# A change to a kernel

A Trainium2 kernel in Tile. Each change is traced through the code before it is run; then its result is given, and at the end why.

## The inputs

From the reference program:

~~~python
D_MODEL = 1024
BATCH = 1
SEQ = 1024
DEPTH = 2
DEC_BATCH = 8
DEC_SEQ = 8
PAST_LEN = 8192
PAGE_SIZE = 128
N_MIXERS = 2
N_A = (DEPTH + N_MIXERS - 1) // N_MIXERS
N_B = DEPTH // N_MIXERS
N_META = 16
EPS = 1e-6
GDN_HEADS = 8
GDN_DK = 128
GDN_DV = 128
GDN_KEY = GDN_HEADS * GDN_DK
GDN_VAL = GDN_HEADS * GDN_DV
GDN_CONV_CH = 2 * GDN_KEY + GDN_VAL
GDN_PROJ = GDN_CONV_CH + GDN_VAL + 2 * GDN_HEADS
GDN_CONV_W = 4
GDN_CHUNK = 64
POOL_WINDOWS = (2, 4, 8, 16)
POOL_GROUPS = 4
POOL_GW = D_MODEL // POOL_GROUPS
POOL_BUF = max(POOL_WINDOWS) - 1
D_FF = 2816
FFN_CONV_W = 3
kernel_name = 'gdn_pool_convffn_hybrid_step'
_drawn_inputs = setup_inputs
def setup_inputs(seed: int = 0) -> dict:
    key = jax.random.key(seed)
    ks = jax.random.split(key, 22)
    def nrm(k, shape, s):
        return jax.random.normal(k, shape, jnp.float32) * s
    dt = jnp.exp(jax.random.uniform(ks[12], (N_A, GDN_HEADS), jnp.float32,
                                    minval=math.log(1e-3), maxval=math.log(1e-1)))
    return {
        'x_prompt': nrm(ks[0], (BATCH, SEQ, D_MODEL), 1.0),
        'x_sample': nrm(ks[1], (DEC_BATCH, DEC_SEQ, D_MODEL), 1.0),
        'state_gdn_conv': nrm(ks[2], (N_A, DEC_BATCH, GDN_CONV_W - 1, GDN_CONV_CH), 1.0),
        'state_gdn_rec': nrm(ks[3], (N_A, DEC_BATCH, GDN_HEADS, GDN_DK, GDN_DV), GDN_DK ** -0.5),
        'state_pool': nrm(ks[4], (N_B, DEC_BATCH, POOL_BUF, D_MODEL), 1.0),
        'state_ffn_conv': nrm(ks[5], (DEPTH, DEC_BATCH, FFN_CONV_W - 1, 2 * D_FF), 1.0),
        'meta_tokens': nrm(ks[6], (N_META, D_MODEL), 1.0),
        'norm_mix': 1.0 + nrm(ks[7], (DEPTH, D_MODEL), 0.02),
        'norm_ffn': 1.0 + nrm(ks[8], (DEPTH, D_MODEL), 0.02),
        'gdn_w_in': nrm(ks[9], (N_A, D_MODEL, GDN_PROJ), D_MODEL ** -0.5),
        'gdn_conv_w': nrm(ks[10], (N_A, GDN_CONV_W, GDN_CONV_CH), GDN_CONV_W ** -0.5),
        'gdn_A_log': jnp.log(jax.random.uniform(ks[11], (N_A, GDN_HEADS), jnp.float32, minval=1.0, maxval=16.0)),
        'gdn_dt_bias': dt + jnp.log(-jnp.expm1(-dt)),
        'gdn_norm_w': 1.0 + nrm(ks[13], (N_A, GDN_DV), 0.02),
        'gdn_w_out': nrm(ks[14], (N_A, GDN_VAL, D_MODEL), GDN_VAL ** -0.5),
        'pool_w': nrm(ks[15], (N_B, POOL_GROUPS, POOL_GW, POOL_GW), POOL_GW ** -0.5),
        'pool_scale': 1.0 + nrm(ks[16], (N_B, D_MODEL), 0.05),
        'ffn_w_up': nrm(ks[17], (DEPTH, D_MODEL, 2 * D_FF), D_MODEL ** -0.5),
        'ffn_conv_w': nrm(ks[18], (DEPTH, FFN_CONV_W, 2 * D_FF), FFN_CONV_W ** -0.5),
        'ffn_conv_b': nrm(ks[19], (DEPTH, 2 * D_FF), 0.01),
        'ffn_w_down': nrm(ks[20], (DEPTH, D_FF, D_MODEL), D_FF ** -0.5),
        'norm_final': 1.0 + nrm(ks[21], (D_MODEL,), 0.02),
    }
def setup_inputs(seed=0):
    import zlib
    import numpy as np
    out = dict(_drawn_inputs(seed))
    spreads = {}
    factors = {'gdn_norm_w': 12.524,
     'ffn_conv_b': 6.699,
     'norm_final': 20.646,
     'norm_ffn': 2.773,
     'pool_scale': 11.184}
    for name, (base, spread) in spreads.items():
        noise = np.random.default_rng([zlib.crc32(name.encode()), seed]).standard_normal(out[name].shape)
        drawn = base * np.exp(spread * noise) if base else spread * noise
        out[name] = __import__('jax').numpy.asarray(drawn.astype(out[name].dtype))
    for name, factor in factors.items():
        out[name] = (out[name] * factor).astype(out[name].dtype)
    return out
~~~

## The kernel

This version passes the check below. Parts that the changes do not touch are left out, as marked.

~~~python
import heapq
import itertools
from contextlib import ExitStack
import numpy as np
import concourse.bass as bass
import concourse.tile as tile
from concourse import mybir
F32 = mybir.dt.float32
F32R = mybir.dt.float32r
AF = mybir.ActivationFunctionType
ALU = mybir.AluOpType
PSUM = bass.MemoryType.PSUM
DRAM = bass.MemoryType.DRAM
P = 128
D = 1024
KT = 8
N_META = 16
SEQ = 1024
NPR = N_META + SEQ
NSEQ = 8
LS = 8
NSA = NSEQ * LS
NT = NPR + NSA
CH = 368
NCH = 3
PC2 = NPR - 2 * CH
NTP = 1152
NU = 9
H = 8
FF = 2816
NPAIR = 22
NUP = 44
EPS = 1e-6
NEG = -1e30
GROUPS = ((0, 3), (3, 3), (6, 3))
NEWTON = ((0, 3), (3, 3), (6, 2))
GW = 384
PROWS = 10
TAIL0 = 1024
INV = 2.6
NTAIL = N_META + NSA
C_NM0, C_NF0, C_NM1, C_NF1, C_NFIN, C_PSC = 0, 8, 16, 24, 32, 40
C_GCW = 48
C_GNW = 144
C_FCW = 145
C_FCB = C_FCW + 2 * NUP * 3
C_ALOG = C_FCB + 2 * NUP
C_DTB = C_ALOG + 1
NCV = C_DTB + 1
K_ONE, K_PR = 0, 128
NCK = 128 + 64
K_ID, K_MF, K_MT, K_RB = 0, 128, 256, 384
NCM = 384 + 9
class Slots:
    def __init__(self):
        self.t = 0
        self.n = 0
        self.q = []
    def tick(self):
        self.t += 1
        while self.q and self.q[0][0] <= self.t:
            heapq.heappop(self.q)[2]()
    def drain(self):
        while self.q:
            self.t = max(self.t, self.q[0][0])
            heapq.heappop(self.q)[2]()
    def spawn(self, gen, prev=None):
        job = Job(gen, prev)
        def step(at):
            if not job.done:
                d = job.step()
                if d is not None:
                    self.n += 1
                    heapq.heappush(self.q, (at + d, self.n, lambda: step(at + d)))
        step(self.t)
        return job
class Job:
    def __init__(self, gen, prev=None):
        self.gen, self.done, self.prev = gen, False, prev
    def step(self):
        if self.prev and not self.prev.done:
            return 1
        d = next(self.gen, None)
        self.done = d is None
        return d
    def finish(self):
        if self.prev:
            self.prev.finish()
        while not self.done:
            self.step()
class Stream:
    def __init__(self, nc, slots, seq, pool, tag, bufs, stages, delay=8):
        self.nc, self.slots, self.seq = nc, slots, seq
        self.pool, self.tag, self.bufs, self.stages, self.delay = pool, tag, bufs, stages, delay
        self.st, self.parts, self.spare = {}, {}, []
        self.nf = self.ns = self.low = 0
    def need(self, i):
        while self.ns <= i:
            if self.nf == self.ns:
                self._fetch()
            self._prep()
    def prep(self, most=2):
        while most and self.ns < min(self.nf, self.low + self.bufs) \
                and self.slots.t - self.st[self.ns][1] >= self.delay:
            self._prep()
            most -= 1
    def free(self, low):
        self.low = low
        for i in [i for i in self.parts if i < low]:
            del self.parts[i]
        self.fetch()
    def fetch(self, n=0):
        while self.nf < min(self.ns + (n or self.stages), len(self.seq)):
            self._fetch()
    def _prep(self):
        st = self.st.pop(self.ns)[0]
        hi = self.pool.tile([P, 512], F32R, tag=self.tag + "h", name="whi", bufs=self.bufs)
        lo = self.pool.tile([P, 512], F32R, tag=self.tag + "l", name="wlo", bufs=self.bufs)
        self.nc.scalar.copy(hi, st)
        self.nc.gpsimd.tensor_tensor(lo, st, hi.bitcast(F32), op=ALU.subtract)
        self.parts[self.ns] = (hi, lo)
        self.ns += 1
    def _fetch(self):
        st = self.spare.pop() if self.spare else \
            self.pool.tile([P, 512], F32, tag=self.tag + "s", name="wst", bufs=self.stages)
        self.nc.sync.dma_start(out=st, in_=self.seq[self.nf])
        self.st[self.nf] = (st, self.slots.t)
        self.nf += 1
# ... lines 129 to 131 left out
    def deficit(f, x):
        return f[1] * min(1.0, (x - f[2]) / (f[3] - f[2])) - f[4]
# ... lines 134 to 153 left out
def build(nc, tc, I, O, stop=None):
    es = ExitStack()
    V, A, G, T, SY = nc.vector, nc.scalar, nc.gpsimd, nc.tensor, nc.sync
    slots = Slots()
    def pool(name, bufs=1, ctx=es, space=None, side=None):
        kw = {"reuse_waits": "tile", "side": side}
        if space == DRAM:
            kw = {"space": space}
        elif space == PSUM:
            kw = {"space": space, "reuse_waits": "tile"}
        return ctx.enter_context(tc.tile_pool(name=name, bufs=bufs, **kw))
    per = pool("per")
    dr = pool("dr", space=DRAM)
    cv = per.tile([P, NCV], F32, name="cv")
    ck = per.tile([P, NCK], F32, name="ck")
    epsc = per.tile([P, 1], F32, name="epsc")
    V.memset(epsc, EPS)
    onec = per.tile([P, 1], F32, name="onec")
# ... lines 172 to 174 left out
    cm = mixp.tile([P, NCM], F32, name="cm")
    ident = cm[:, K_ID:K_ID + P]
    ones = ck[:, K_ONE:K_ONE + P]
    hhi = hlo = None
    def new_h(ctx):
        nonlocal hhi, hlo
        hp = pool("hp", 1, ctx)
        hhi = hp.tile([P, KT, NT], F32R, name="hhi")
        hlo = hp.tile([P, KT, NT], F32R, name="hlo")
    def col(c):
        return cv[:, c:c + 1]
    def ck_(c):
        return slice(c * CH, (c + 1) * CH)
    def v3(a, t=P):
        return a.rearrange("p (u t) -> p u t", t=t)
    def flat(a):
        return a.rearrange("p u t -> p (u t)")
    table = [None]
    def lnexp():
        if table[0] != "ln":
            A.preload_act_table_set("natural_log_exp_and_others")
        table[0] = "ln"
    def silu(out, in_, f=AF.Silu):
        table[0] = None
        A.activation(out, in_, f)
    def mm3(ps, hi, lo, kts, rhi, rlo, start=True, stop=True, tick=2):
        n = len(kts)
        for j, (w, k) in enumerate(kts):
            ws = slice(w * P, (w + 1) * P)
            T.matmul(ps, hi[:, ws], rhi(k), start=start and j == 0, stop=False)
            T.matmul(ps, hi[:, ws], rlo(k), start=False, stop=False)
            T.matmul(ps, lo[:, ws], rhi(k), start=False, stop=stop and j == n - 1)
            if tick and (j + 1) % tick == 0:
                slots.tick()
    def hview(c):
        return (lambda k: hhi[:, k, ck_(c)]), (lambda k: hlo[:, k, ck_(c)])
    KALL = [(k, k) for k in range(KT)]
    def rstd_steps(xc, tp, psp, tag, out, pace=1):
        acc = tp.tile([P, 2, CH], F32, tag="nac", name="nac")
        sqs = []
        for i in range(4):
            sq = tp.tile([P, 2, CH], F32, tag="nsq", name="nsq")
# ... lines 217 to 221 left out
        yield pace
        V.tensor_tensor(acc[:, 0, :], acc[:, 0, :], acc[:, 1, :], op=ALU.add)
        yield 2 * pace
        ss = psp.tile([P, 512], F32, tag=tag, name="ss")
        T.matmul(ss[:, :CH], ones, acc[:, 0, :], start=True, stop=True)
        yield 1
        r = tp.tile([P, CH], F32, tag="nr", name="nr")
        lnexp()
        A.activation(r, ss[:, :CH], AF.Ln, bias=epsc, scale=1.0 / D)
        A.activation(r, r, AF.Exp, scale=-0.5)
        out.append(r)
        yield pace
    def norm_steps(xc, wcol, c, tp, psp, tag, pace=1, pace2=1):
        out = []
        yield from rstd_steps(xc, tp, psp, tag, out, pace)
        yield from scale_steps(xc, wcol, c, tp, out[0], pace=pace2)
    def scale_steps(xc, wcol, c, tp, r, even=V, odd=G, pace=1):
        s = ck_(c)
        late = None
        for k in range(KT):
            hf = tp.tile([P, CH], F32, tag="nhf", name="nhf")
            V.scalar_tensor_tensor(hf, xc[:, k, :], col(wcol + k), r, op0=ALU.mult, op1=ALU.mult)
            if late:
                late()
            A.copy(hhi[:, k, s], hf)
            def late(k=k, hf=hf):
                (odd if k % 2 else even).tensor_tensor(hlo[:, k, s], hf, hhi[:, k, s].bitcast(F32),
                                                       op=ALU.subtract)
# ... lines 250 to 252 left out
    kd_d = [dr.tile([P, NTP], F32, name=f"kd{h}") for h in range(H)]
    qd_d = [dr.tile([P, NTP], F32, name=f"qd{h}") for h in range(H)]
    vd_d = [dr.tile([P, NTP], F32, name=f"vd{h}") for h in range(H)]
    zd_d = [dr.tile([P, NTP], F32, name=f"zd{h}") for h in range(H)]
    Qd_d = dr.tile([H, P, NTP], F32, name="Qd")
    xb_d = dr.tile([P, 4096], F32, name="xb")
    xt_d = dr.tile([P, 4096], F32, name="xt")
    x8_d = dr.tile([H, P, P], F32, name="x8")
    grow_d = dr.tile([H, NTP], F32, name="grow")
    brow_d = dr.tile([H, NTP], F32, name="brow")
    cols = mixp.tile([P, NU, 3, H], F32, name="cols")
# ... lines 264 to 266 left out
    ab = pool("ab", 1, ea)
    pg = pool("apg", 4, ea, PSUM)
    px = pool("apx", 4, ea, PSUM)
    AHEAD = 4
# ... lines 271 to 278 left out
    cst = ab.tile([P, 24, NSEQ, 3], F32, name="cst")
    tailp = ab.tile([P, 24, 3], F32, name="tailp")
    tails = ab.tile([P, 24, NSEQ, 3], F32, name="tails")
    def conv_chunk(t, c, ps, dst):
        n = CH if c < 2 else PC2
        b = c * CH
        w = [col(C_GCW + 4 * t + j) for j in range(4)]
        rp = ab.tile([P, 3 + CH + 3 * NSEQ], F32, tag="raw", name="raw", bufs=3)
        V.tensor_copy(rp[:, 0:3], tailp[:, t, :]) if c else V.memset(rp[:, 0:3], 0.0)
        A.copy(rp[:, 3:3 + n], ps[:, :n])
        acc = ab.tile([P, CH], F32, tag="acc", name="acc", bufs=3)
        A.activation(acc, ps[:, :CH], AF.Copy, scale=w[3])
        if c == 2:
            rs = v3(rp[:, 3 + n:], 3 + LS)
# ... lines 293 to 295 left out
        for d in (1, 2, 3):
            V.scalar_tensor_tensor(acc[:, :n], rp[:, 3 - d:3 - d + n], w[3 - d], acc[:, :n],
                                   op0=ALU.mult, op1=ALU.add)
        if c == 2:
            as_ = v3(acc[:, n:CH], LS)
            for d in (1, 2, 3):
                V.scalar_tensor_tensor(as_, rs[:, :, 3 - d:3 - d + LS], w[3 - d], as_,
                                       op0=ALU.mult, op1=ALU.add)
            G.tensor_copy(tails[:, t, :, :], rs[:, :, LS:LS + 3])
        silus.append(lambda: silu(dst[:, b:b + CH], acc))
    silus = []
    def flush(n):
        while len(silus) > n:
            silus.pop(0)()
    busy = []
    def l2norm(dst, kind):
        while busy:
            yield 1
        busy.append(dst)
        sq = ab.tile([P, NT], F32, tag="sq", name="sq")
        rr = ab.tile([P, NT], F32, tag="rr", name="rr")
        A.activation(sq, dst[:, :NT], AF.Square)
        yield 10
        lnexp()
        for c in range(NCH):
            ss = px.tile([P, 512], F32, tag="px", name="ss")
            T.matmul(ss[:, :CH], ones, sq[:, ck_(c)], start=True, stop=True)
            A.activation(rr[:, ck_(c)], ss[:, :CH], AF.Ln, bias=epsc)
        A.activation(rr, rr, AF.Exp, scale=-0.5)
        if kind == "q":
            V.scalar_tensor_tensor(dst[:, :NT], dst[:, :NT], float(P) ** -0.5, rr, op0=ALU.mult, op1=ALU.mult)
# ... lines 327 to 330 left out
    def rows_steps(lg):
        a_ = slice(32, 40)
        R = kp.tile([P, NTP], F32, tag="Q", name="R", bufs=2)
        sm = kp.tile([P, NTP], F32, tag="E", name="sm", bufs=2)
        g = kp.tile([P, NTP], F32, tag="E", name="g", bufs=2)
        t1 = kp.tile([P, NTP], F32, tag="Gb", name="t1")[:, :NT]
        t2 = kp.tile([P, NTP], F32, tag="Bb", name="t2")[:, :NT]
        nA = ab.tile([P, 1], F32, name="nA")
        SY.dma_start(out=sm, in_=I["scanm"])
        G.memset(R, 0.0)
        G.memset(g[a_], 0.0)
        silu(R[0:8, :NT], lg[0:8, :NT], AF.Sigmoid)
        A.activation(t1[a_], lg[a_, :NT], AF.Abs, bias=cv[a_, C_DTB:C_DTB + 1])
        A.activation(t2[a_], lg[a_, :NT], AF.Relu, bias=cv[a_, C_DTB:C_DTB + 1])
        lnexp()
        A.activation(nA[a_], cv[a_, C_ALOG:C_ALOG + 1], AF.Exp)
        A.activation(t1[a_], t1[a_], AF.Exp, scale=-1.0)
        A.activation(t1[a_], t1[a_], AF.Ln, bias=onec[a_])
        yield 2
        V.tensor_scalar(nA[a_], nA[a_], -1.0, None, op0=ALU.mult)
        V.tensor_tensor(t1[a_], t1[a_], t2[a_], op=ALU.add)
        V.tensor_scalar(g[a_, :NT], t1[a_], nA[a_], None, op0=ALU.mult)
        V.tensor_tensor_scan(R[a_], sm[a_], g[a_], 0.0, op0=ALU.mult, op1=ALU.add)
        SY.dma_start(out=brow_d, in_=R[0:8])
        SY.dma_start(out=grow_d, in_=R[a_])
# ... lines 356 to 365 left out
        for g0, gn in GROUPS:
            ps = px.tile([P, 3, P], F32, tag="px", name="pt")
# ... lines 368 to 370 left out
            V.tensor_copy(cols[:, g0:g0 + gn, :, :], pv[:, :, :, 0:8])
        A.activation(cols[:, :, 2, :], cols[:, :, 2, :], AF.Exp)
        yield 1
    def k_steps(h, kT):
        while busy or not rows[0].done or h > 1 and not kj[h - 2].done:
            yield 1
        Gb = kp.tile([P, NTP], F32, tag="Gb", name="Gb")
        Bb = kp.tile([P, NTP], F32, tag="Bb", name="Bb")
        SY.dma_start(out=Gb, in_=grow_d[h:h + 1, :].partition_broadcast(P))
        SY.dma_start(out=Bb, in_=brow_d[h:h + 1, :].partition_broadcast(P))
        E = kp.tile([P, NTP], F32, tag="E", name="E", bufs=2)
        for u in range(NU):
            s = slice(u * P, (u + 1) * P)
            m = cm[:, K_MF:K_MF + P] if u < 8 else cm[:, K_MT:K_MT + P]
            V.scalar_tensor_tensor(E[:, s], Gb[:, s], cols[:, u, 1, h:h + 1], m,
                                   op0=ALU.subtract, op1=ALU.add)
        yield from l2norm(kT, "k")
        A.activation(E, E, AF.Exp)
        G.tensor_tensor(E, E, Bb, op=ALU.mult)
        Q = kp.tile([P, NU, P], F32, tag="Q", name="Q", bufs=2)
        yield 11
        SY.dma_start(out=kd_d[h], in_=kT)
        for g0, gn in GROUPS:
            ps = px.tile([P, 3, P], F32, tag="px", name="kk")
# ... lines 395 to 403 left out
        SY.dma_start(out=Qd_d[h], in_=flat(Q))
    def q_steps(h, qT):
        yield from l2norm(qT, "q")
        yield 8
        SY.dma_start(out=qd_d[h], in_=qT)
    def spill(dd, t):
        yield 2
        SY.dma_start(out=dd, in_=t)
# ... lines 412 to 429 left out
    def inverses(sp):
        Qb = sp.tile([P, 64, 64], F32, name="Qb")
        Qt = sp.tile([P, 16, 16], F32, name="Qt")
# ... lines 433 to 440 left out
        Xa = sp.tile([P, PROWS, 64], F32, name="Xa")
        Xb = sp.tile([P, 64 - PROWS, 64], F32, name="Xb")
        ta = sp.tile([P, PROWS * (64 - PROWS)], F32, name="ta")
        tb = sp.tile([P, 1024], F32, name="tb")
        Xt = sp.tile([P, 16, 16], F32, name="Xt")
        G.memset(tb, 0.0)
        SY.dma_start(out=x8_d.rearrange("h p t -> p h t"), in_=v3(tb))
# ... lines 448 to 453 left out
        XT = Qb.rearrange("p b a -> p a b")
        SY.dma_start(out=xb_d[:, 0:64 * PROWS], in_=flat(Xa))
        SY.dma_start(out=xb_d[:, 64 * PROWS:], in_=flat(Xb))
# ... lines 457 to 461 left out
        SY.dma_start(out=xt_d, in_=flat(Qb))
# ... lines 463 to 466 left out
    def a_begin(i):
        kind, h = order[i]
        if kind == "k":
            if h >= 3:
                kj[h - 3].finish()
        elif len(oj) >= 3:
            oj[-3].finish()
        outs[i] = ab.tile([P, NTP], F32, tag="ko" if kind == "k" else "oo", name="out", bufs=3)
        if kind != "ba":
            G.memset(outs[i][:, NT:], 0.0)
    def a_half(x, ps, c):
        i, m = half[x]
        wa.need(x)
        rh, rl = hview(c)
        hi, lo = wa.parts[x]
        mm3(ps[:, :CH], hi, lo, [(k, 4 * m + k) for k in range(4)], rh, rl, start=m == 0, stop=m == 1)
        if c == NCH - 1:
            wa.free(x + 1)
        wa.prep()
        wa.fetch()
    def a_out(i, c, ps):
        kind, h = order[i]
        if kind == "ba":
            A.copy(outs[i][0:40, ck_(c)], ps[0:40, :CH])
        elif kind == "z":
            silu(outs[i][:, ck_(c)], ps[:, :CH])
        else:
            conv_chunk(tid[i], c, ps, outs[i])
            flush(1)
            return
        flush(0)
    def a_chunk(i, c):
        ps = pg.tile([P, 512], F32, tag="pg", name="ps")
        for m in range(2):
            a_half(2 * i + m, ps, c)
        a_out(i, c, ps)
    def a_first(c):
        pss = [pg.tile([P, 512], F32, tag="pg", name="ps") for i in range(AHEAD)]
        for m in range(2):
            for i in range(AHEAD):
                a_half(AHEAD * m + i, pss[i], c)
                if m:
                    a_out(i, c, pss[i])
                    if c == NCH - 1 and i == 0:
                        a_done(0)
    def a_done(i):
        kind, h = order[i]
        dst = outs.pop(i)
        if kind == "ba":
            rows.append(slots.spawn(rows_steps(dst)))
            oj.append(rows[0])
        elif kind == "k":
            kj.append(slots.spawn(k_steps(h, dst)))
        elif kind == "q":
            oj.append(slots.spawn(q_steps(h, dst)))
        else:
            oj.append(slots.spawn(spill((vd_d if kind == "v" else zd_d)[h], dst)))
    with ExitStack() as en:
        np_ = pool("np", 2, en)
        class TP:
            def tile(self, shape, dt, tag, name):
                return np_.tile(shape, dt, tag=tag, name=name, bufs={"nhf": 4, "nsq": 3, "nac": 1, "nr": 2}[tag])
        tp = TP()
        xcs = []
        def xload(c, n):
            xcs.append(np_.tile([P, KT, CH], F32, tag="xc", name="xc"))
            for k in range(0, KT, n):
                SY.dma_start(out=xcs[c][:, k:k + n, :], in_=I["xT"][c][:, k:k + n, :])
        lnexp()
        SY.dma_start(out=ck, in_=I["ctab"])
        xload(0, 2)
        SY.dma_start(out=cv, in_=I["cvec"])
        for nm in ("sq", "rr"):
            t = ab.tile([P, NT], F32, tag=nm, name=nm)
# ... lines 541 to 544 left out
        SY.dma_start(out=cm, in_=I["cmat"])
        SY.dma_start(out=cst, in_=I["gcs"])
        rs = [[] for c in range(NCH)]
        def rstd(c, pace=1):
            return rstd_steps(xcs[c], tp, px, "px", rs[c], pace)
        def scale(c, pace=1):
            yield from scale_steps(xcs[c], C_NM0, c, tp, rs[c][0], odd=G if c else V, pace=pace)
        first, second = Job(rstd(0)), Job(rstd(1))
# ... lines 553 to 557 left out
        wa.need(1)
        job = Job(scale(0))
        for x in range(2, 2 * AHEAD):
            job.step()
            if x % 2 and x < 7:
                second.step()
            wa.need(x)
        job.finish()
        for i in range(AHEAD):
            a_begin(i)
        xload(2, 4)
        def upto(job, n, then):
            while not job.done:
                yield n
                job.step()
            yield from then
        job = slots.spawn(upto(second, 1.6, scale(1, 0.25)))
        a_first(0)
        job.finish()
        job = slots.spawn(itertools.chain(rstd(2, 1.4), scale(2, 0.25)))
        a_first(1)
        job.finish()
    ek = ExitStack()
    kp = pool("kp", 1, ek)
# ... lines 582 to 589 left out
    def load(h):
        t = heads.setdefault(h, {})
        for nm in "GBkqv":
            t[nm] = cl.tile([P, NTP], F32, tag="l" + nm, name="l" + nm)
        SY.dma_start(out=t["G"], in_=grow_d[h:h + 1, :].partition_broadcast(P))
        SY.dma_start(out=t["B"], in_=brow_d[h:h + 1, :].partition_broadcast(P))
        for nm, src in (("q", qd_d), ("k", kd_d), ("v", vd_d)):
            SY.dma_start(out=t[nm], in_=src[h])
    def load2(h):
        t = heads.setdefault(h, {})
        t["Q"] = cl.tile([P, 8, P], F32, tag="lQ", name="lQ", bufs=2)
        t["T8"] = cl.tile([P, 1, P], F32, tag="l8", name="l8", bufs=2)
        SY.dma_start(out=flat(t["Q"]), in_=Qd_d[h][:, 0:TAIL0])
        for a in range(2):
            b = slice(64 * a, 64 * a + 64)
            for d, src in ((Tbd, xt_d), (Xbd, xb_d)):
                SY.dma_start(out=d[b, :, b],
                             in_=src[64 * a + 8 * h:64 * a + 8 * h + 8, :].rearrange("u (j t) -> j u t", t=64))
        SY.dma_start(out=t["T8"][:, 0, :], in_=x8_d[h])
    pend = []
    def flush_pend():
        while pend:
            pend.pop(0)()
    def pause(cost):
        yield cost
        flush_pend()
    def newton(h, psp, tag):
        Q = heads[h]["Q"]
        def mm(g0, gn, lh, rh):
            ps = psp.tile([P, 3, P], F32, tag=tag, name="nw")
            for u in range(gn):
                T.matmul(ps[:, u, :], lh[:, u, :], rh[:, u, :], start=True, stop=True)
            return ps[:, :gn, :]
        ms = []
        for g0, gn in NEWTON:
            m = cl.tile([P, 3, P], F32, tag="nm", name="nm", bufs=3)[:, :gn, :]
            ps = mm(g0, gn, Q[:, g0:g0 + gn, :], Tbd[:, g0:g0 + gn, :])
            pend.append(lambda m=m, ps=ps: A.copy(m, ps))
            ms.append(m)
            yield from pause(0.22 * gn)
        for (g0, gn), m in zip(NEWTON, ms):
            g = slice(g0, g0 + gn)
            p2 = mm(g0, gn, m, Xbd[:, g, :])
            pend.append(lambda g=g, p2=p2: V.scalar_tensor_tensor(Q[:, g, :], Xbd[:, g, :], 2.0, p2,
                                                                  op0=ALU.mult, op1=ALU.subtract))
            yield from pause(0.22 * gn)
    def after_inverses():
# ... lines 637 to 640 left out
        Xbd = cl.tile([P, 8, P], F32, name="Xbd")
        Tbd = cl.tile([P, 8, P], F32, name="Tbd")
# ... lines 643 to 649 left out
    def background(budget):
        nonlocal bg
        credit[0] += budget
        while bg and credit[0] > 0:
            c = next(bg, None)
            if c is None:
                bg = ()
                slots.spawn(after_inverses())
            else:
                credit[0] -= c
    bg = sub = None
    credit = [0.0]
    for i in range(AHEAD, len(order)):
        a_begin(i)
        for c in range(NCH):
            a_chunk(i, c)
            if c == 0 and i > AHEAD:
# ... lines 667 to 677 left out
    SY.dma_start(out=O["gconv_p"], in_=tailp)
    SY.dma_start(out=O["gconv_s"], in_=tails)
# ... lines 680 to 686 left out
    xT = xp.tile([P, KT, NT], F32, name="xT")
    cw = pool("cw", 1)
    NG = 6
    ENDS = ((2, 6), (6, 2))
    units, items = [], []
    wdl = [(None, 2 * p + j, m) for p in range(H // 2) for m in range(2) for j in range(2)]
    for l, (m0, m1) in enumerate(ENDS):
        for p0, p1 in ((0, m0), (m0, NPAIR - m1), (NPAIR - m1, NPAIR)):
            prs = range(p0, p1)
            if p0 == m0:
                for i in prs:
                    units += [(l, i, hf, c) for hf in range(2) for c in range(NCH)]
                    w = [[len(wdl)], [len(wdl) + 1]]
                    wdl += [(l, i, 0), (l, i, 1)]
                    items += [(l, (i,), c, w) for c in range(NCH)]
                continue
            for c in range(NCH):
                units += [(l, i, hf, c) for i in prs for hf in range(2)]
                for i in prs[::2]:
                    w = []
                    for m in range(2):
                        w.append([len(wdl), len(wdl) + 1])
                        wdl += [(l, i, m), (l, i + 1, m)]
                    items.append((l, (i, i + 1), c, w))
    wul, utile = [], []
    for l, i, hf, c in units:
        if not wul or wul[-1] != (l, i, hf):
            wul.append((l, i, hf))
        utile.append(len(wul) - 1)
    wd = Stream(nc, slots, [(I["w_out"][i] if l is None else I["w_dn"][l, i])[:, 512 * m:512 * m + 512]
                            for l, i, m in wdl], cw, "d", 4, 2)
    def gtile(nm):
        return cw.tile([P, GW], F32R, tag=nm, name=nm, bufs=NG)
# ... lines 720 to 726 left out
    kbm = c1.tile([P, NTP + 80], F32, name="kbm")
    qdm = c1.tile([P, NTP + 80], F32, name="qdm")
    Sall = c1.tile([P, NU, P], F32, name="Sall")
    kdm = c1.tile([P, NU, P], F32, name="kdm")
    G.memset(kbm, 0.0)
    G.memset(qdm, 0.0)
    S2 = [c1.tile([P, P], F32, name=f"S{i}") for i in range(2)]
    passed = [0] * H
    oready = {}
    def prep(h):
        t = heads[h]
        Gb, Bb = t["G"], t["B"]
        eGl = c2.tile([P, 17], F32, tag="eGl", name="eGl")
        A.activation(eGl[:, 0:8], Gb[:, 127:1024:128], AF.Exp)
        A.activation(eGl[:, 8:17], Gb[:, NPR - 1:NT:LS], AF.Exp)
        t["eGl"] = eGl
        for nm in ("kb", "qdd", "kd", "bv", "AT"):
            t[nm] = {}
        for gi, (g0, gn) in enumerate(GROUPS):
# ... lines 746 to 748 left out
            def tl(nm):
                return c2.tile([P, gn, P], F32, tag=nm, name=nm, bufs=5)
            E = c1.tile([P, 3, P], F32, tag="E", name="E", bufs=2)
            eG = c1.tile([P, 3, P], F32, tag="eG", name="eG", bufs=2)
            A.activation(eG, v3(Gb[:, s]), AF.Exp)
            for u in range(gn):
                m = cm[:, K_MF:K_MF + P] if g0 + u < 8 else cm[:, K_MT:K_MT + P]
                V.scalar_tensor_tensor(E[:, u, :], Gb[:, (g0 + u) * P:(g0 + u + 1) * P],
                                       cols[:, g0 + u, 1, h:h + 1], m, op0=ALU.subtract, op1=ALU.add)
            yield from pause(0.15)
            A.activation(E, E, AF.Exp)
            qd = tl("qd")
            G.tensor_tensor(qd, v3(t["q"][:, s]), eG, op=ALU.mult)
# ... lines 762 to 764 left out
            ps = pq.tile([P, 3, P], F32, tag="pq", name="qk")
# ... lines 766 to 768 left out
            AT = tl("AT")
            pend.append(lambda: V.tensor_tensor(AT, ps, E, op=ALU.mult))
            yield from pause(0.22 * gn)
            for nm, src, ci in (("kd", "k", 2), ("bv", "v", 0)):
                pt = pq.tile([P, 3, P], F32, tag="pq", name="tr")
# ... lines 774 to 777 left out
                def evac():
                    for u in range(gn):
                        A.activation(d[:, u, :], pt[:, u, :], AF.Copy, scale=cols[:, g0 + u, ci, h:h + 1])
                pend.append(evac)
                yield from pause(0.11 * gn)
            t["kb"][g0], t["qdd"][g0], t["AT"][g0] = kb, qd, AT
    def zload(h):
        heads[h]["z"] = zs = c1.tile([P, NTP], F32, tag="lz", name="lz", bufs=2)
        SY.dma_start(out=zs, in_=zd_d[h])
    def chain(h):
# ... lines 788 to 790 left out
        SY.dma_start(out=Sall[:, 1:, :], in_=I["srec"][h])
        later = Slots()
        S = None
        def gated(gi, op):
# ... lines 795 to 798 left out
            sq = c2.tile([P, GW], F32, tag="osq", name="osq")
            osb = c2.tile([P, GW], F32, tag="osb", name="osb")
            A.activation(sq, of, AF.Square)
            yield 1
            V.scalar_tensor_tensor(osb, of, col(C_GNW), zs[:, s], op0=ALU.mult, op1=ALU.mult)
            yield 1
            ss = pq.tile([P, 512], F32, tag="pq", name="ss")
            T.matmul(ss[:, :GW], ones, sq, start=True, stop=True)
            yield 1
            A.activation(sq, ss[:, :GW], AF.Ln, bias=epsc, scale=1.0 / P)
            yield 1
            A.activation(sq, sq, AF.Exp, scale=-0.5)
            yield 1
            V.tensor_tensor(osb[:, :n], osb[:, :n], sq[:, :n], op=ALU.mult)
            yield 1
            while len(oready) >= NG:
                if not next(wo):
                    slots.tick()
            ohi, olo = gtile("ghi"), gtile("glo")
# ... lines 818 to 820 left out
        def step():
            flush_pend()
            slots.tick()
            later.tick()
        for gi, (g0, gn) in enumerate(GROUPS):
            op = po.tile([P, 3, P], F32, tag="po", name="op")
            while g0 not in t["AT"]:
                next(cur)
            kb, qd, kd, bv, AT = (t[nm][g0] for nm in ("kb", "qdd", "kd", "bv", "AT"))
            if gi == 2:
# ... lines 831 to 836 left out
            for u in range(gn):
                c = g0 + u
                TT = t["Q"][:, c, :] if c < 8 else t["T8"][:, 0, :]
                if c == 8 and h + 1 < H:
                    zload(h + 1)
                if c == 8 and h + 2 < H:
                    while not nwj[h + 1]:
                        next(cur, None)
                    load2(h + 2)
                R = bv[:, u, :]
                if c > 0:
                    pp = pc.tile([P, 3 * P], F32, tag="pc", name="pp")
# ... lines 849 to 854 left out
                    R = c2.tile([P, P], F32, tag="R", name="R")
# ... lines 856 to 864 left out
                pv = pc.tile([P, 3 * P], F32, tag="pc", name="pv")
                T.matmul(pv[:, :P], TT, R, start=True, stop=True)
                vn = c2.tile([P, 1, P], F32, tag="vn", name="vn")
# ... lines 868 to 870 left out
                if c < 8:
                    pS = pc.tile([P, 3 * P], F32, tag="pc", name="pS")
# ... lines 873 to 876 left out
                    else:
                        V.scalar_tensor_tensor(Sn, S, eGl[:, c:c + 1], pS[:, :P], op0=ALU.mult, op1=ALU.add)
                    S = Sn
                    T.matmul(op[:, u, :], vn[:, 0, :], AT[:, u, :], start=c == 0, stop=True)
                    step()
                    yield 1.0
                else:
                    T.matmul(op[:, u, :], vn[:, 0, :], AT[:, u, :], start=False, stop=True)
                    for i in range(3):
                        pS = pc.tile([P, 3 * P], F32, tag="pc", name="pS")
# ... lines 887 to 889 left out
                        for b in range(3 * i, 3 * i + 3):
                            V.scalar_tensor_tensor(Sall[:, b, :], Sall[:, b, :], eGl[:, 8 + b:9 + b],
                                                   pS[:, (b % 3) * P:(b % 3 + 1) * P], op0=ALU.mult, op1=ALU.add)
                        if i == 0:
                            later.spawn(gated(gi, op))
# ... lines 895 to 899 left out
        SY.dma_start(out=O["grec_p"][h], in_=Sall[:, 0, :])
        SY.dma_start(out=O["grec_s"][h], in_=Sall[:, 1:, :])
# ... lines 902 to 904 left out
    def wouts(psum):
        for p in range(H // 2):
            hs = (2 * p, 2 * p + 1)
            for g in range(3):
# ... lines 909 to 912 left out
                s = slice(g * GW, g * GW + n)
                for m in range(KT):
                    x = 4 * p + 2 * (m // 4)
                    wd.low = x if g == 2 else 4 * p
# ... lines 917 to 919 left out
                    for j, (ohi, olo, _) in enumerate(os_):
# ... lines 921 to 923 left out
                        if j == 0:
                            yield from pause(0.49)
                    pend.append(lambda m=m, s=s, ps=ps, n=n: V.tensor_tensor(xT[:, m, s], xT[:, m, s], ps[:, :n],
                                                                           op=ALU.add))
                    wd.prep(1)
                    if m == KT - 1:
                        for h in hs:
                            del oready[h, g]
                        if hs[1] == H - 1:
                            flush_pend()
                            done.append(g)
                    yield from pause(0.49)
    lnexp()
    nwj = [None] * (H + 2)
    cur = None
    def nxt(h):
        nonlocal cur
        if h == 0:
            yield from prep0
            load(1)
            wd.fetch()
            for c in range(NCH):
                SY.dma_start(out=xT[:, :, ck_(c)], in_=I["xT"][c])
            yield from newton(1, pq, "pq")
        if h + 1 < H:
# ... lines 949 to 958 left out
    while 0 not in heads[0].get("AT", ()):
        next(prep0)
    zload(0)
    load2(1)
    banks = itertools.repeat((pw, "pw"))
    def wbank():
        pl, tag = next(banks)
        return pl.tile([P, 512], F32, tag=tag, name="wo")
    wo = wouts(wbank)
# ... lines 968 to 979 left out
    f1 = pool("f1", 1)
    f2 = pool("f2", 2)
    pg = pool("fpg", 2, space=PSUM)
    pd = pool("fpd", 4, space=PSUM)
    class FT:
        def tile(self, shape, dt, tag, name):
            return f2.tile(shape, dt, tag="sw" if tag == "nac" else tag, name=name,
                                                    bufs={"nhf": 3, "nr": 1}.get(tag))
    ft = FT()
    def xchunk(c):
        return xT[:, :, ck_(c)]
    wu = Stream(nc, slots, [I["w_up"][l, i + NPAIR * hf][:, 512 * m:512 * m + 512]
                            for l, i, hf in wul for m in range(2)], pool("fu", side="right"), "u", 5, 3)
    CR = 2 + CH + 2 * NSEQ
    fsts, tps = {}, {}
    def conv(l, n, c, ps, acc):
        m = CH if c < 2 else PC2
        w = [col(C_FCW + (l * NUP + n) * 3 + j) for j in range(3)]
        fst, tp_ = fsts[l], tps[l]
        rp = f2.tile([P, CR], F32, tag="raw", name="raw", bufs=3)
        V.tensor_copy(rp[:, 0:2], tp_[:, n, :]) if c else V.memset(rp[:, 0:2], 0.0)
        A.copy(rp[:, 2:2 + m], ps[:, :m])
        A.activation(acc, ps[:, :CH], AF.Identity, scale=w[2], bias=col(C_FCB + l * NUP + n))
        if c == 2:
            rs = v3(rp[:, 2 + m:], 2 + LS)
            G.tensor_copy(rs[:, :, 0:2], fst[:, n, :, :])
            A.copy(rs[:, :, 2:], v3(ps[:, m:CH], LS))
        V.tensor_copy(tp_[:, n, :], rp[:, m:m + 2])
        for d in (1, 2):
            V.scalar_tensor_tensor(acc[:, :m], rp[:, 2 - d:2 - d + m], w[2 - d], acc[:, :m],
                                   op0=ALU.mult, op1=ALU.add)
        if c == 2:
            as_ = v3(acc[:, m:CH], LS)
            for d in (1, 2):
                V.scalar_tensor_tensor(as_, rs[:, :, 2 - d:2 - d + LS], w[2 - d], as_,
                                       op0=ALU.mult, op1=ALU.add)
            G.tensor_copy(fst[:, n, :, :], rs[:, :, LS:])
    gs = {}
    def up(pos):
        l, i, hf, c = units[pos]
        t = utile[pos]
        ps = pg.tile([P, 512], F32, tag="pg", name="up")
        rh, rl = hview(c)
        for k0 in (0, 4):
            hi, lo = wu.parts[2 * t + k0 // 4]
            mm3(ps[:, :CH], hi, lo, [(k - k0, k) for k in range(k0, k0 + 4)], rh, rl,
                start=k0 == 0, stop=k0 == 4, tick=1)
            if k0 == 0 and (pos + 1 == len(units) or utile[pos + 1] != t):
                wu.free(2 * t + 1)
            wu.prep()
            wu.fetch()
        acc = f2.tile([P, CH], F32, tag=f"acc{hf}", name="acc", bufs=3 - hf)
        conv(l, i + NPAIR * hf, c, ps, acc)
        if hf == 0:
            silu(acc, acc)
            gs[i, c] = acc
        else:
            V.tensor_tensor(acc, acc, gs.pop((i, c)), op=ALU.mult)
            ghi, glo = gtile("ghi")[:, :CH], gtile("glo")[:, :CH]
            A.copy(ghi, acc)
            G.tensor_tensor(glo, acc, ghi.bitcast(F32), op=ALU.subtract)
            gs[l, i, c] = (ghi, glo, pos)
    LAG = 2
    def downs():
        for l, prs, c, w in items:
            while True:
                g = [gs.get((l, i, c)) for i in prs]
                if all(g) and now[0] >= g[-1][2] + LAG:
                    break
                yield 0
            s = ck_(c)
            for m in range(KT):
                ws_ = w[m // 4]
                wd.need(ws_[-1])
                ps = pd.tile([P, 512], F32, tag="pd", name="dn")
                for j, (x, (ghi, glo, _)) in enumerate(zip(ws_, g)):
                    hi, lo = wd.parts[x]
                    mm3(ps[:, :CH], hi, lo, [(m % 4, 0)], lambda k: ghi, lambda k: glo, tick=0,
                        start=j == 0, stop=j == len(g) - 1)
                V.tensor_tensor(xT[:, m, s], xT[:, m, s], ps[:, :CH], op=ALU.add)
                for _ in prs:
                    slots.tick()
                if len(prs) == 1 and c < 2:
                    low = w[0][0]
                else:
                    low = ws_[-1] + 1 if m % 4 == 3 else ws_[0]
                wd.prep(1)
                wd.free(low)
                if m == KT - 1:
                    for i in prs:
                        del gs[l, i, c]
                    if prs[-1] == NPAIR - 1:
                        chain_job(after[l](c))
                yield len(prs)
    HB = 15
    C2W = HB + PC2 + NSEQ * (HB + LS)
    hist = f1.tile([P, KT, HB], F32, name="hist")
    G.memset(hist, 0.0)
    ready = {}
    def mixer_steps(c):
        out = []
        xc = xchunk(c)
        wt = {}
        def wload(g):
            wt[g] = f2.tile([P, 512], F32, tag="wpl", name="wpl")
            SY.dma_start(out=wt[g], in_=I["w_pool"][g // 2][:, 512 * (g % 2):512 * (g % 2) + 512])
        psts = {}
        def pload(k):
            psts[k] = f2.tile([P, NSEQ, HB], F32, tag="pst", name="pst")
            SY.dma_start(out=psts[k], in_=I["pst"][:, k, :, :])
        wload(0)
        wload(1)
        if c == 2:
            pload(0)
            pload(1)
        yield from rstd_steps(xc, ft, pd, "pd", out, 6)
        r = out[0]
        n = CH if c < 2 else PC2
        L = HB + CH if c < 2 else C2W
        s = ck_(c)
        pls = []
        def mix(g):
            for m in range(2):
                k = 2 * g + m
                ps = pd.tile([P, 512], F32, tag="pd", name="pool")
                for i in range(2):
                    b = (2 * i + m) * P
                    T.matmul(ps[:, :CH], wt[g][:, b:b + P], pls[2 * g + i], start=i == 0, stop=i == 1)
                V.scalar_tensor_tensor(xT[:, k, s], ps[:, :CH], col(C_PSC + k), xT[:, k, s],
                                       op0=ALU.mult, op1=ALU.add)
            if g < 2:
                wload(g + 2)
        for g in range(4):
            win = 2 << g
            k0 = 2 * g
            for k in (k0, k0 + 1):
                hb = flat(f2.tile([P, 2, CH], F32, tag="nsq", name="hb"))[:, :C2W]
                V.tensor_copy(hb[:, 0:HB], hist[:, k, :])
                V.scalar_tensor_tensor(hb[:, HB:HB + n], xc[:, k, :n], col(C_NM1 + k), r[:, :n],
                                       op0=ALU.mult, op1=ALU.mult)
                if c == 2:
                    hs = v3(hb[:, HB + n:], HB + LS)
                    G.tensor_copy(hs[:, :, 0:HB], psts.pop(k))
                    if k + 2 < KT:
                        pload(k + 2)
                    V.scalar_tensor_tensor(hs[:, :, HB:], v3(xc[:, k, n:], LS), col(C_NM1 + k), v3(r[:, n:], LS),
                                           op0=ALU.mult, op1=ALU.mult)
                    SY.dma_start(out=O["pool_s"][:, k, :, :], in_=hs[:, :, LS:])
                V.tensor_copy(hist[:, k, :], hb[:, n:n + HB])
                s_prev, w = hb, 1
                yield 2
                while w < win:
                    s_new = flat(f2.tile([P, 2, CH], F32, tag="sw", name="sw"))[:, :C2W]
                    a = 2 * w - 1
                    V.tensor_tensor(s_new[:, a:L], s_prev[:, a:L],
                                    s_prev[:, a - w:L - w], op=ALU.add)
                    s_prev = s_new
                    w *= 2
                    yield 2
                pl = f2.tile([P, CH], F32, tag="nhf", name="pl", bufs=3)
                V.scalar_tensor_tensor(pl[:, :n], s_prev[:, HB:HB + n], 1.0 / win, hb[:, HB:HB + n],
                                       op0=ALU.mult, op1=ALU.subtract)
                if c == 0:
                    pr = ck[:, K_PR + 16 * g:K_PR + 16 * g + 16]
                    V.tensor_tensor(pl[:, 0:16], s_prev[:, HB:HB + 16], pr, op=ALU.mult)
                    V.tensor_tensor(pl[:, 0:16], pl[:, 0:16], hb[:, HB:HB + 16], op=ALU.subtract)
                if c == 2:
                    V.scalar_tensor_tensor(v3(pl[:, n:], LS), v3(s_prev[:, HB + n:], HB + LS)[:, :, HB:], 1.0 / win,
                                           hs[:, :, HB:], op0=ALU.mult, op1=ALU.subtract)
                pls.append(pl)
                yield 2
                if k == k0 and g:
                    mix(g - 1)
        yield 8
        mix(3)
        yield 2
        if c == 2:
            SY.dma_start(out=O["pool_p"], in_=hist)
        out = []
        yield from rstd_steps(xc, ft, pd, "pd", out, 4)
        ready[c] = slots.spawn(scale_steps(xc, C_NF1, c, ft, out[0], odd=V, pace=4))
    def fin_steps(c):
        out = []
        yield from rstd_steps(xchunk(c), ft, pd, "pd", out, 3)
        for k in range(KT):
            V.scalar_tensor_tensor(xT[:, k, ck_(c)], xT[:, k, ck_(c)], col(C_NFIN + k), out[0],
                                   op0=ALU.mult, op1=ALU.mult)
            if k % 4 == 3:
                SY.dma_start(out=O["yT"][c][:, k - 3:k + 1, :], in_=xT[:, k - 3:k + 1, ck_(c)])
                yield 1
    jobs = []
    def chain_job(gen):
        jobs.append(slots.spawn(gen, jobs[-1] if jobs else None))
    after = (mixer_steps, fin_steps)
    wu.free(0)
    started = 0
    banks = itertools.cycle(((pw, "pw"), (pd, "pd")))
    for _ in wo:
        slots.tick()
        wu.prep()
        wu.fetch()
        while started < len(done):
            jobs.append(slots.spawn(norm_steps(xchunk(started), C_NF0, started, ft, pd, "pd", 2.5, 2),
                                    jobs[-1] if jobs else None))
            started += 1
    now = [0]
    dn = downs()
    for pos, (l, i, hf, c) in enumerate(units):
        now[0] = pos
        if i == 0 and hf == 0:
            if c == 0:
                tps[l] = f1.tile([P, NUP, 2], F32, tag="ftp", name="ftp")
                fsts[l] = f1.tile([P, NUP, NSEQ, 2], F32, tag="fst", name="fst")
                SY.dma_start(out=fsts[l], in_=I["fcs"][l])
            jobs[3 * l + c].finish()
            if l:
                ready[c].finish()
        if hf:
            while sum(len(x) == 3 for x in gs) >= NG:
                next(dn)
        wu.need(2 * utile[pos] + 1)
        up(pos)
        wu.free(2 * utile[min(pos + 1, len(units) - 1)])
        if (i, hf, c) == (NPAIR - 1, 1, NCH - 1):
            SY.dma_start(out=O["ffn_p"][l], in_=tps[l])
            SY.dma_start(out=O["ffn_s"][l], in_=fsts[l])
            if stop == "F0":
                return es
        n = 0
        while n < 4:
            d = next(dn, 0)
            n += d
            if not d:
                break
    for _ in dn:
        now[0] += 1
    for j in jobs:
        j.finish()
    slots.drain()
    return es
_F = np.float32
def _shape_constants():
# ... lines 1222 to 1233 left out
    for g in range(4):
        ct[:, K_PR + 16 * g:K_PR + 16 * g + 16] = 1.0 / np.minimum(2 << g, np.arange(16) + 1.0)
    sm = np.ones((P, NTP), _F)
    sm[:, 0:NPR:P] = 0.0
    sm[:, NPR:NT:LS] = 0.0
    sm[:, NT:] = 0.0
    return ct, cm, sm
def _layout(v):
    f = {k: np.asarray(a) for k, a in v.items()}
    x = np.concatenate([f["meta_tokens"], f["x_prompt"][0], f["x_sample"].reshape(NSA, D)], axis=0)
    xT = x.reshape(NCH, CH, KT, P).transpose(0, 3, 2, 1)
    def tiles(w, nt):
        return w.reshape(KT, P, nt, P).transpose(2, 1, 0, 3).reshape(nt, P, KT * P)
    w = f["gdn_w_in"][0]
    ba = np.zeros((D, P), _F)
# ... lines 1249 to 1252 left out
    def fm(a):
        a = a.reshape(a.shape[:-1] + (a.shape[-1] // P, P))
        return np.moveaxis(a, (-1, -2), (0, 1))
    for c, a in ((C_NM0, f["norm_mix"][0]), (C_NF0, f["norm_ffn"][0]), (C_NM1, f["norm_mix"][1]),
                 (C_NF1, f["norm_ffn"][1]), (C_NFIN, f["norm_final"]), (C_PSC, f["pool_scale"][0])):
        cv[:, c:c + KT] = fm(a)
    cv[:, C_GCW:C_GCW + 96] = fm(f["gdn_conv_w"][0]).reshape(P, 96)
    cv[:, C_GNW] = f["gdn_norm_w"][0]
# ... lines 1261 to 1266 left out
    arr = {
        "xT": xT,
        "w_in": w_in,
        "w_out": f["gdn_w_out"][0].reshape(H, P, D),
        "w_up": np.stack([tiles(f["ffn_w_up"][l], NUP) for l in range(2)]),
        "w_dn": f["ffn_w_down"].reshape(2, NPAIR, P, D),
        "w_pool": f["pool_w"][0].reshape(2, 2, 2, P, 256).transpose(0, 3, 1, 2, 4).reshape(2, P, D),
        "cvec": cv,
# ... lines 1275 to 1283 left out
_OUT = {
    "yT": (NCH, P, KT, CH),
    "gconv_p": (P, 24, 3),
    "gconv_s": (P, 24, NSEQ, 3),
    "grec_p": (H, P, P),
    "grec_s": (H, P, NSEQ, P),
    "pool_p": (P, KT, 15),
    "pool_s": (P, KT, NSEQ, 15),
    "ffn_p": (2, P, NUP, 2),
    "ffn_s": (2, P, NUP, NSEQ, 2),
}
def _returned(o):
    def tm(a):
        a = np.moveaxis(a, (0, 1), (-1, -2))
        return np.ascontiguousarray(a).reshape(a.shape[:-2] + (-1,))
    y = o["yT"].transpose(0, 3, 2, 1).reshape(NT, D)
    c = np.ascontiguousarray
    return (
# ... lines 1302 to 1312 left out
def program(arrays, stop=None):
    import concourse.bacc as bacc
    nc = bacc.Bacc("TRN2", target_bir_lowering=False, num_devices=1)
    I = {n: nc.dram_tensor("i_" + n, a.shape, F32, kind="ExternalInput").ap() for n, a in arrays.items()}
    O = {n: nc.dram_tensor("o_" + n, s, F32, kind="ExternalOutput").ap() for n, s in _OUT.items()}
    with tile.TileContext(nc) as tc:
        with tc.manual_schedule():
            build(nc, tc, I, O, stop).close()
    return nc
def kernel(**inputs):
    from concourse.bass_utils import run_bass_kernel_spmd
    arrays = _layout(inputs)
    nc = program(arrays)
    r = run_bass_kernel_spmd(nc, [{"i_" + n: a for n, a in arrays.items()}], core_ids=[0])
    return _returned({n: np.asarray(r.results[0]["o_" + n]) for n in _OUT})
~~~

## The check

Each version is built for the chip and then run in the instruction-level simulator with its race detector on. The run must end, and the outputs must be finite and agree with the reference within bounds. A version can fail by a data race, a semaphore race, a deadlock, NaN or inf, wrong values, a read of memory that it has not written, or a refusal by the build. The simulator fills memory that was never written with NaN and refuses most reads of bytes that still belong to an earlier tile. Tile gives a tile its slot at its first write; tiles of one tag take their slots in the order in which the code first writes them, while other ready work may be reordered; a deadlock over slots is found when the kernel is built. The race detector takes semaphore waits and drains, with what follows from them, as order. Queue order serves between TensorE's matmuls and transposes, except in the row-tile case below; on another engine it does not order a compute instruction's write after an earlier compute instruction's read, whatever the distance. It also counts as data races, when nothing orders them, two engines on one PSUM bank and 32-partition quadrant, reads included; two matmuls from different row tiles of one tiling mode into one bank and quadrant; and two Pool instructions in which different Q7 cores both read or both write the same 16 partitions, the cores being counted from each operand's start partition. A wait on an engine's compute instruction covers its earlier compute instructions. Most reads of SBUF or PSUM bytes last written under another tensor's name are refused, padding included.

## Change 1, to the kernel above

~~~diff
--- before.py
+++ after.py
@@ -1048,6 +1048,7 @@
                     break
                 yield 0
             s = ck_(c)
+            last = fin_last() if (l, prs[-1], c) == (1, NPAIR - 1, NCH - 1) else None
             for m in range(KT):
                 ws_ = w[m // 4]
                 wd.need(ws_[-1])
@@ -1057,6 +1058,8 @@
                     mm3(ps[:, :CH], hi, lo, [(m % 4, 0)], lambda k: ghi, lambda k: glo, tick=0,
                         start=j == 0, stop=j == len(g) - 1)
                 V.tensor_tensor(xT[:, m, s], xT[:, m, s], ps[:, :CH], op=ALU.add)
+                if last:
+                    next(last)
                 for _ in prs:
                     slots.tick()
                 if len(prs) == 1 and c < 2:
@@ -1068,7 +1071,9 @@
                 if m == KT - 1:
                     for i in prs:
                         del gs[l, i, c]
-                    if prs[-1] == NPAIR - 1:
+                    if last:
+                        next(last, None)
+                    elif prs[-1] == NPAIR - 1:
                         chain_job(after[l](c))
                 yield len(prs)
     HB = 15
@@ -1167,6 +1172,36 @@
             if k % 4 == 3:
                 SY.dma_start(out=O["yT"][c][:, k - 3:k + 1, :], in_=xT[:, k - 3:k + 1, ck_(c)])
                 yield 1
+    def fin_last():
+        s = ck_(NCH - 1)
+        sqs, xw = [], {}
+        ss = pg.tile([P, 512], F32, tag="pg", name="ss")
+        def add(k):
+            T.matmul(ss[:, :CH], ones, sqs[k], start=k == 0, stop=k == KT - 1)
+        for k in range(KT):
+            sq = f2.tile([P, CH], F32, tag="nhf", name="sq", bufs=3)
+            A.activation(sq, xT[:, k, s], AF.Square)
+            sqs.append(sq)
+            if k >= 5:
+                xw[k] = f2.tile([P, 512], F32, tag="wpl", name="xw")[:, :CH]
+                A.activation(xw[k], xT[:, k, s], AF.Copy, scale=col(C_NFIN + k))
+            if k >= 2:
+                add(k - 2)
+            yield
+        add(KT - 2)
+        add(KT - 1)
+        r = f2.tile([P, CH], F32, tag="nr", name="r", bufs=1)
+        lnexp()
+        A.activation(r, ss[:, :CH], AF.Ln, bias=epsc, scale=1.0 / D)
+        A.activation(r, r, AF.Exp, scale=-0.5)
+        for k, n in ((5, 1), (0, 2), (6, 1), (2, 2), (7, 1), (4, 1)):
+            for i in range(k, k + n):
+                if i in xw:
+                    G.tensor_tensor(xT[:, i, s], xw[i], r, op=ALU.mult)
+                else:
+                    V.scalar_tensor_tensor(xT[:, i, s], xT[:, i, s], col(C_NFIN + i), r, op0=ALU.mult, op1=ALU.mult)
+            SY.dma_start(out=O["yT"][NCH - 1][:, k:k + n, :], in_=xT[:, k:k + n, s])
+        yield
     jobs = []
     def chain_job(gen):
         jobs.append(slots.spawn(gen, jobs[-1] if jobs else None))
~~~

### Trace

**Step 1. Hunks in order.**
- Hunk 1, `downs`: `last = fin_last() if (l, prs[-1], c) == (1, NPAIR - 1, NCH - 1) else None` makes a generator for one item only.
- Hunk 2: after each add into `xT[:, m, s]`, `next(last)` runs one trip of that generator.
- Hunk 3: at `m == KT - 1`, `next(last, None)` replaces `chain_job(after[l](c))` for that item.
- Hunk 4: `fin_last` itself. It touches one PSUM tile of tag `pg`, `f2` tiles of tags `nhf` (bufs 3), `wpl` (no `bufs` given) and `nr` (bufs 1), `xT` chunk 2 and `O["yT"][2]`.

**Step 2. Which item, and how many trips?** `ENDS[1]` is (6, 2), so the last segment of layer 1 is `range(20, 22)`. Its items have `prs` (20, 21) and c = 0, 1, 2. The test is met once, at l = 1, prs[-1] = 21, c = 2, which is the final item. The loop over m makes 8 trips, and `next(last)` is called 8 times. The body yields once per k for k = 0..7, so no call runs off the end. The ninth call runs the tail up to its closing `yield`. `fin_last` is a local of `build` bound before `dn` is advanced, and so are `pg`, `f2` and `lnexp`. Control flow closes.

**Step 3. Is chunk 2 of `xT` final when read?** Trip k runs just after `V.tensor_tensor(xT[:, m, s], ...)` with m = k, on the last item, so column block k of chunk 2 gets no further add. The two ACT reads come after it in code order, and Tile tracks that dependency. The values are right.

**Step 4. PSUM.** `ss` takes one of the two `fpg` banks. Its matmuls write `ss[:, :CH]`, 368 fp32, with `start` at k = 0 and `stop` at k = 7. The down matmuls interleaved between them use `pd` tiles, and two live tiles do not share a bank, so their `start` clears other banks' bits only. The Trainium skill's PSUM page confines that clear to the bank written. The last `up` comes before this item: the item needs `gs` of its last unit, so no later `up` wants the `pg` slots. This closes.

**Step 5. Tag `nhf`, 3 slots.** sq0, sq1 and sq2 fill the slots at k = 0, 1, 2. At k = 2 `add(0)` is issued after sq2. At k = 3 sq3 needs sq0's slot, whose only reader `add(0)` is already in the code. At k = 7 sq7 needs sq4's slot, and sq4's reader `add(4)` was issued at k = 6. Each reuse waits on earlier work only. This closes by `if k >= 2: add(k - 2)`.

**Step 6. Tag `wpl`: how many slots, and how many live tiles?** The tile is
`xw[k] = f2.tile([P, 512], F32, tag="wpl", name="xw")[:, :CH]`
and the pool is `f2 = pool("f2", 2)`. The only other user, `wload`, also passes no `bufs`: `f2.tile([P, 512], F32, tag="wpl", name="wpl")`. The tag therefore has 2 slots.

The earlier tenants are mixer weights of layer 0's end. `jobs[3 * l + c].finish()` for l = 1 has run all the mixers before layer 1's units, so both slots become free once those matmuls are done.

Trips with `k >= 5`:
- k = 5: `A.activation(xw[5], ...)` takes slot 0.
- k = 6: `A.activation(xw[6], ...)` takes slot 1.
- k = 7: `A.activation(xw[7], ...)` is the third first write and needs the slot of `xw[5]`.

Where is `xw[5]` last read? Only in the tail: `G.tensor_tensor(xT[:, i, s], xw[i], r, op=ALU.mult)` with i = 5. No earlier reader exists. That line stands after the write of `xw[7]` in the code, and it needs `r`.

**Step 7. Can the slot be freed before `xw[7]` is written?** The chain is as follows. `xw[7]`'s write on ACT waits for the release of `xw[5]`. That release waits for the Pool multiply of i = 5. That multiply waits for `r`. `r` is written by the Ln and Exp activations, which are on ACT and come after `xw[7]`'s write in the code. ACT is strict FIFO, so if the code's order is the queue's order, Ln never starts. This is a cycle: xw[7] → xw[5]'s release → Pool multiply → r → ACT queue behind xw[7].

Could Ln be moved ahead of the blocked write? By data alone Ln needs `ss` with `add(7)`, and sq7 is written before `xw[7]`, so a reordering scheduler could break the cycle. The build, however, runs under `with tc.manual_schedule():`, and the whole kernel's interleaving by `Slots` and `Job` is written as the order to issue. Under that order nothing on ACT moves ahead of `xw[7]`, and the cycle stands. A slot cycle of this kind is found at build.

Does the slicing `[:, :CH]` or the differing name give a separate tag? No: `tag="wpl"` is explicit.

**Step 8. Tag `nr`, 1 slot.** `rstd_steps` for c = 0 and 1 of `fin_steps` uses the same tag through `FT`, with bufs 1. If `fin_steps(1)` has written its `r` but has not yet emitted its k = 4..7 reads when `fin_last` writes its own `r`, that is a second cycle of the same kind. Whether the tick count lands in that window depends partly on left-out lines of `rstd_steps`, so it stays open. If `fin_steps(1)` has not reached its `r`, it merely waits on `fin_last`'s multiplies, which are already emitted.

**Step 9. Tail operands.** The index list (5), (0,1), (6), (2,3), (7), (4) covers all eight k, with DMAs of `k:k+n` over exactly the blocks just written. The Pool multiplies read SBUF only and write SBUF fp32. `A.activation(..., AF.Copy, scale=col(...))` has the form already used in `conv_chunk`. The in-place V products have `r` in SBUF. For i = 5..7 the weighted copy times `r` equals x·w·r, so the values agree. These places close.

**Step 10. Weighing.** The values, PSUM use and index coverage hold. The fault is the third `wpl` tile alive at once in a two-slot tag: its write precedes, on ACT, the work that would free a slot. It depends on no timing under the manual order. The `nr` overlap is only possible. The forecast is a deadlock over slots, reported while the kernel is being built. The remaining doubt is whether the scheduler would slip Ln ahead of the blocked write.

Verdict before the run: it deadlocks (chance of passing: 5 in 100).

### Result

The version deadlocked.

~~~text
DeadlockException: Deadlock detected!
Tile xw_27320 (needed by I-27321, InstActivation from kernel.py::1187) is waiting for a slot of tag 'wpl' of pool 'f2' (bufs=2); all of that tag's slots are held by xw_27293, xw_27307.
If the tiles on a line above must be live at the same time, raise bufs= for their tag or give some of them another tag.
  line 1360, in kernel: nc = program(arrays)
  line 1353, in program: with tile.TileContext(nc) as tc:
~~~

## Trying a fix

Steps 6 and 7 found this fault: `xw_27320` is the write for k = 7, and the holders `xw_27293` and `xw_27307` are k = 5 and 6 under `wpl`, bufs=2. Three slots are needed; `raw`, bufs=3, idle after the last `conv`, supplies them without space.

~~~diff
--- before.py
+++ after.py
@@ -1184,5 +1184,5 @@
             sqs.append(sq)
             if k >= 5:
-                xw[k] = f2.tile([P, 512], F32, tag="wpl", name="xw")[:, :CH]
+                xw[k] = f2.tile([P, CR], F32, tag="raw", name="xw", bufs=3)[:, :CH]
                 A.activation(xw[k], xT[:, k, s], AF.Copy, scale=col(C_NFIN + k))
             if k >= 2:
~~~

The three `xw` tiles get the three slots of `raw`. `CR` is 386, at least the 368 columns used, so the pool does not grow. The last `up` stands before this item, so every reader of the old `rp` tiles is already emitted. The single `nr` slot stays a risk: `fin_steps(1)` would have to hold `r` unread at the tail. With likely yields in the left-out lines of `rstd_steps`, its `r` comes after the item's 16 ticks. Chance of passing: 88 in 100.

The patched version passed the check.

The pass confirms that three slots of `raw` hold the three `xw` tiles with no second slot cycle; the patched version was not run on a chip. The patch cures the fault and gives up no part of the change, though `xw` now waits for the last `rp` readers. The forecast's `nr` timing was a guess at left-out lines of `rstd_steps`; the run shows only that no deadlock arose there, not which `r` came first.

## Why change 1 failed

The rule that decides comes from the check's account of slots and from the code: tiles that must live together may not outnumber their tag's slots, the pool default included. Before the change `wpl` was used only by `wload`, which asks for weights `g + 2` after the matmuls of `mix(g)` have read the older ones, so no more than two were alive.

On a chip. The build stops while the instructions are being ordered, so no program exists and nothing reaches a chip.

The trace in hindsight. The forecast was right, and steps 6 and 7 decided it. One sentence of step 6 is too wide: `jobs[3 * l + c].finish()` runs each chunk's mixer before that chunk's layer 1 units, not all the mixers before all of them. All are still run before the last item, so nothing else in the trace changes.

Step 7's claim that nothing on ACT moves ahead of the blocked write under `manual_schedule()` was a guess about the builder; the deadlock agrees with it. Step 8's doubt about `nr` rested partly on left-out lines of `rstd_steps`. The patched version leaves that tag at one slot and passed, so the overlap made no cycle there; the pass does not show whether `fin_steps(1)` took its `r` before or after `fin_last`.

To carry over. When a change keeps tiles of an existing tag until a later tail reads them, count the tiles written before the first such read against that tag's `bufs`, the pool default included. Check too whether the freeing read depends on work placed after the blocked write.
